# A change to a kernel

A Trainium2 kernel in raw Bass. Each change is traced through the code before it is run; then its result is given, and at the end why.

## The inputs

From the reference program:

~~~python
D_MODEL = 2048
BATCH = 1
SEQ = 256
DEPTH = 1
CHUNK = 64
N_META = 16
Q_BLOCK = 128
EPS = 1e-6
D_SSM = D_MODEL // 2
SSM_GROUP = 16
N_SSM_GROUPS = D_SSM // SSM_GROUP
SSM_STATE = 64
DT_MIN = 1e-3
DT_MAX = 1e-1
MLA_HEADS = 8
QK_NOPE = 128
QK_ROPE = 64
V_HEAD = 128
Q_LORA = 512
KV_LORA = 256
D_ATTN = MLA_HEADS * V_HEAD
ROPE_BASE = 10000.0
D_MIX = D_SSM + D_ATTN
D_IN = D_SSM + Q_LORA + KV_LORA + QK_ROPE
D_FF = 5504
CONV_W = 3
_first_inputs = first_inputs
_narrow_inputs = first_inputs
DEPTH_2 = 2
HEAD_DIM = 128
N_MIXERS = 4
HEADS_PER_MIXER = D_MODEL // HEAD_DIM // N_MIXERS
GROUP_WIDTH = HEADS_PER_MIXER * HEAD_DIM
MIX_WIDTH = N_MIXERS * GROUP_WIDTH
ROPE_THETA = 500000.0
ROPE_FRACTION = 4
NSA_KV_WIDTH = HEAD_DIM
NSA_CMP_BLOCK = 32
NSA_CMP_STRIDE = 16
NSA_CMP_HIDDEN = 256
NSA_SLC_BLOCK = 64
NSA_TOPK = 16
NSA_LOCAL_BLOCKS = 2
NSA_WINDOW = 512
DIFF_QK_DIM = HEAD_DIM // 2
D_FF_2 = 5632
CONV_WIDTH = 3
NEG_INF = -1e30
FORCE_SCORE = 1e9
def setup_inputs(seed=0):
    out = dict(first_inputs(seed))
    for name, value in second_inputs(seed + 1).items():
        if name != "x":
            out[name + "_2"] = value
    return out
def setup_inputs(seed=0):
    import zlib
    import numpy as np
    out = dict(_drawn_inputs(seed))
    spreads = {}
    factors = {'lam_re': 3.229,
     'norm_mix_pre_2': 8.0,
     'norm_mix_post_2': 8.0,
     'norm_mlp_pre_2': 8.0,
     'norm_mlp_post_2': 8.0,
     'nsa_pe_k_2': 8.0,
     'nsa_pe_v_2': 8.0,
     'nsa_cmp_k1_2': 8.0,
     'nsa_cmp_k2_2': 8.0,
     'nsa_cmp_v1_2': 8.0,
     'nsa_cmp_v2_2': 7.11,
     'fox_forget_bias_2': 8.0,
     'diff_lambda_2': 8.0,
     'diff_norm_2': 64.0,
     'mlp_conv_b_2': 28.234}
    for name, (base, spread) in spreads.items():
        noise = np.random.default_rng([zlib.crc32(name.encode()), seed]).standard_normal(out[name].shape)
        drawn = base * np.exp(spread * noise) if base else spread * noise
        out[name] = jnp.asarray(drawn.astype(out[name].dtype))
    for name, factor in factors.items():
        out[name] = (out[name] * factor).astype(out[name].dtype)
    return out
~~~

## The kernel

This version passes the check below. Parts that the changes do not touch are left out, as marked.

~~~python
import math
from contextlib import ExitStack
import concourse.bass as bass
import numpy as np
from concourse import mybir
F32 = mybir.dt.float32
F32R = mybir.dt.float32r
ALU = mybir.AluOpType
ACT = mybir.ActivationFunctionType
P = 128
D = 2048
DC = D // P
# ... lines 13 to 17 left out
T1 = META + SEQ
# ... lines 19 to 23 left out
QT1 = ((0, 80), (80, 128), (208, 64))
PAIRS = 32
J1 = T1 // 4
ANGLES = (1, 2, 3, 4, 8, 16, 32, 64, 128, 256)
SPANS = [(2 ** j, min(2 ** j, J1 - 2 ** j)) for j in range(7)]
S0 = 4
LATE = (2, 6, 10)
KEYS1 = (80, 208, 272)
# ... lines 32 to 41 left out
TOKW = 272
# ... lines 43 to 47 left out
        at = [slots + h for h in range(halves)]
# ... lines 49 to 84 left out
    at = 0
# ... lines 86 to 104 left out
TK = T1 - META + 2
# ... lines 106 to 112 left out
    at = 0
# ... lines 114 to 173 left out
    def at(self, name, shape, offset, dtype=F32):
        self.serial += 1
        return self.nc.alloc_sbuf_tensor_at(f"{name}_{self.serial}", shape, dtype, offset=self.base + offset)
R_RAW = 0
R_WHI = R_RAW + RAW * TILE * 4
R_X = R_WHI + RAW * TILE * 4
CH = T1 * 4
R_XN = R_X + 16 * CH
R_F = R_XN + 32 * CH
R_Y = R_F + 32 * CH
R_C = R_Y + 16 * CH
R_C_SIZE = NC2 * 4 + 64
R_V = R_C + (R_C_SIZE + 31) // 32 * 32
R_S = R_V + (max(NV1, NV2) * 4 + 31) // 32 * 32
R_END = 212864
def build(nc, ins, outs, dbg=None, upto=None):
    ctx = ExitStack()
    with ctx:
        b = Builder(nc, ctx)
        assert R_S + 24000 < R_END, (R_S, R_END)
        sem = lambda n: ctx.enter_context(nc.semaphore(n))
# ... lines 195 to 206 left out
        A = [ctx.enter_context(nc.psum_tensor(f"att{s}", [P, 512], F32)) for s in range(4)]
        stream = ins["stream"]
        class Phase:
# ... lines 210 to 216 left out
            def sem(self, name):
                s = nc.alloc_semaphore(f"{self.name}_{name}")
                self.sems.append(s)
                return s
# ... lines 221 to 231 left out
        xT = b.at("xT", [P, DC, T1], R_X)
# ... lines 233 to 236 left out
        u1 = b.at("u", [P, 16, T1], R_Y)
        cur = {"c": c1, "map": C1}
        def cst(name, n):
            return cur["c"][:, cur["map"][name]:cur["map"][name] + n]
# ... lines 241 to 247 stand in the diff
        kvl = b.at("kv_lo", [P, 2, T1], R_XN + 10 * CH, F32R)
        qn = b.at("q_nope", [P, 8, T1], R_XN + 12 * CH)
        qp = b.at("q_pe", [P, 4, T1], R_XN + 20 * CH)
        kn = b.at("k_nope", [P, 8, T1], R_XN + 24 * CH)
        by_cos_ = b.at("rope_a", [P, 2, T1], R_XN)
        by_sin_ = b.at("rope_b", [P, 2, T1], R_XN + 2 * CH)
# ... lines 254 to 260 stand in the diff
        tc_ = b.at("c_products", [P, 2, 4, 4, 16], R_S + 2048)
        lat = b.at("latent", [P, 7, T1], R_S + 4096)
        kr = b.at("k_rope", [P, T1], R_S + 12288)
        R_W = R_S + 12288 + CH
        rotated = b.at("rotated", [P, 2, 4, J1], R_W)
        scanned = b.at("scanned", [P, 2, 4, J1], R_W + 2 * CH)
        dec = b.at("decay", [P, 4, J1], R_W + 4 * CH)
        xs = b.at("states", [P, 2, 2, 4, J1 + 1], R_W + 5 * CH)
        R_W2 = R_W + 5 * CH + 64 * (J1 + 1)
        rstd0 = b.at("rstd_in", [P, T1], R_W2)
        rstd_q = b.at("rstd_qa", [P, T1], R_W2 + CH)
        sql = b.at("sq_latent", [P, 2, T1], R_W2 + 2 * CH)
# ... lines 273 to 280 stand in the diff
        tz = b.at("taps", [P, 2, 4, P], R_F + 16384)
        ub = [b.at("u_block", [P, BLK], at) for at in (R_F + 20480, R_W2 + 4 * CH)]
        vt = b.at("u_steps", [P, 8, 4, 16], R_F + 20480 + CH)
        vp = b.at("y_steps", [P, 4, P], R_F + 22528 + CH)
        braw = b.at("b_raw", [P, 2, PAIRS, 16], R_F + 24576 + CH)
# ... lines 286 to 297 left out
        NA = len(ANGLES)
        s5raw = b.at("s5_raw", [P, 96], R_Q)
        sm = b.at("s5_small", [P, 8, PAIRS], R_Q + 384)
        pt_ = b.at("power_tmp", [P, 4, PAIRS, 3], R_Q + 384 + 1024)
# ... lines 302 to 308 stand in the diff
        def rotations(eng, h, tmp, part, level, first=0, last=len(SPANS)):
            cos, sin = (tab[:, a, 16 * h:16 * h + 16, :] for a in range(2))
            if first == 0:
                eng.memset(cos[:, :, 0:1], 1.0)
                eng.memset(sin[:, :, 0:1], 0.0).then_inc(level, 1)
            for j in range(first, last):
                k, w = SPANS[j]
                eng.wait_ge(level, j + 1)
                eng.tensor_tensor(cos[:, :, k:k + w], cos[:, :, 0:w], turn(0, j, h, w), ALU.mult)
                eng.tensor_tensor(tmp[:, 0, :, 0:w], sin[:, :, 0:w], turn(1, j, h, w), ALU.mult)
                eng.tensor_tensor(sin[:, :, k:k + w], cos[:, :, 0:w], turn(1, j, h, w), ALU.mult)
                eng.tensor_tensor(tmp[:, 1, :, 0:w], sin[:, :, 0:w], turn(0, j, h, w), ALU.mult).then_inc(part, 1)
                eng.wait_ge(part, j + 1)
                eng.tensor_tensor(cos[:, :, k:k + w], cos[:, :, k:k + w], tmp[:, 0, :, 0:w], ALU.subtract)
                eng.tensor_tensor(sin[:, :, k:k + w], sin[:, :, k:k + w], tmp[:, 1, :, 0:w], ALU.add).then_inc(level, 1)
        units = [(h, i) for h in range(HEADS1) for i in range(3)]
        U = len(units)
        with Phase("front") as ph:
            (s5_in, v_in, c_in, c_rest, s5_rest, eps_set, dt_done, decay, mag_done, angles_done, sines, step, powers, early_to,
             early_part, zeroed, late_to, late_part, d_in, x_paired, c_neg, dec_done, c_part, c_done, bparted, x_done) = (ph.sem(k) for k in (
# ... lines 329 to 331 left out
            (x_high, x_low, x_squared, x_summed, rooted, inverted, l_squared, l_added, l_summed, l_high, l_low, made, by_cos,
             swapped, by_sin) = (ph.sem(k) for k in (
                 "x_high", "x_low", "x_squared", "x_summed", "rooted", "inverted", "l_squared", "l_added", "l_summed", "l_high",
                 "l_low", "made", "by_cos", "swapped", "by_sin"))
            (b_part, b_done, e_made, e_kept, b_turned, b_kept, shifted, t_done, v_turned, v_kept, ub_turned, ub_kept, fed, parts,
# ... lines 337 to 344 stand in the diff
            gain = lambda name, c: v1[:, V1[name] + c:V1[name] + c + 1]
            ident = lambda k: cst("ident", 128)[0:k, 0:k]
            pair = lambda c: slice(4 * c, 4 * c + 4)
            half = lambda g: slice(64 * g, 64 * g + 64)
            @ph.block.sync
            def _(sp):
# ... lines 351 to 372 left out
                sp.wait_ge(x_summed, 8)
# ... lines 374 to 380 left out
                sp.dma_start(xT[:, :, :], ins["hT"].rearrange("p (c t) -> p c t", c=DC)).then_inc(reloaded, 16)
                sp.wait_ge(reloaded, 16)
            @ph.block.gpsimd
            def _(pool):
# ... lines 385 to 397 stand in the diff
                    else:
                        pool.wait_ge(mag_done, 4)
# ... lines 400 to 425 left out
                def back(c):
# ... lines 427 to 434 left out
                        pool.wait_ge(read, c - 1)
                    pool.tensor_tensor(xs[:, c % 2, 0, :, 1:J1 + 1], back_[:, 0, :, :], back_[:, 1, :, :], ALU.subtract)
# ... lines 437 to 449 stand in the diff
                            x = lat[:, 0, :] if i == 0 else qp[:, i - 1, :]
                            pool.wait_ge(bank_free, USE0["q_b", 2] + 4)
                            if i >= 2:
                                pool.wait_ge(bank_free, USE0["rope", 0] + i - 1)
                            pool.tensor_tensor(by_cos_[:, i % 2, :], x, cst("cos", T1), ALU.mult).then_inc(by_cos, 1)
# ... lines 455 to 459 left out
            def _(pe):
# ... lines 461 to 464 left out
                def in_step(n, c):
                    at = slice(c * P, c * P + P)
                    return step3(bank(USE0["in", n])[:, 0:T1], whi[:, slot(n), at], wlo[:, slot(n), at], xh[:, c, :], xl[:, c, :],
# ... lines 468 to 474 stand in the diff
                    if c >= 2:
# ... lines 476 to 544 left out
                def side(n):
                    c, odd = divmod(n - S0, 2)
                    if odd:
                        if 0 <= c < 8:
                            turn_v(c)
                        if 0 <= c - 1 < 8:
                            readout(c - 1)
                        if 0 <= c < 8:
                            feed(c)
                    else:
                        if 0 <= c - 2 < 8:
                            turn_y(c - 2)
                        if 0 <= c < 8:
                            taps(c)
                            turn_b(c)
                            shift(c)
                            turn_u(c)
# ... lines 562 to 575 stand in the diff
                    pe.wait_ge(w_lo, n + 1)
                    if USE0["in", n] >= 4:
                        pe.wait_ge(bank_free, USE0["in", n] - 3)
                    for c in range(DC):
                        m = in_step(n, c)
                    m.then_inc(w_used, 1)
                    if n == 14:
# ... lines 583 to 585 left out
                        pe.matmul(bank(use)[:, 0:T1], cst("ones", 128), sql[:, 0, :], start=True, stop=True).then_inc(l_summed, 1)
                    side(n)
                for i in range(3):
# ... lines 589 to 601 left out
                    if i == 0:
# ... lines 603 to 605 left out
                        pe.matmul(bank(use)[:, 0:T1], cst("ones", 128), sql[:, 0, :], start=True, stop=True).then_inc(l_summed, 1)
# ... lines 607 to 646 left out
                def scores(u):
# ... lines 648 to 652 left out
                    if u >= 2:
                        pe.wait_ge(masked, u - 1)
                    pe.matmul(A[u % 2][0:nq, 0:nk], qn[:, h, q0:q0 + nq], kn[:, h, 0:nk], start=True, stop=False, skip_group_check=True)
                    pe.matmul(A[u % 2][0:nq, 0:nk], qp[rows, h // 2, q0:q0 + nq], kr[rows, 0:nk], start=False, stop=True,
                              skip_group_check=True).then_inc(scored, 1)
                def turn_p(u):
                    h, i = units[u]
                    nq = QT1[i][1]
# ... lines 661 to 672 stand in the diff
                    nq = QT1[i][1]
                    pe.wait_ge(copied, u + 1)
                    if u == 0:
                        pe.wait_ge(bank_free, UB)
                    if u >= 2:
                        pe.wait_ge(taken, u - 1)
# ... lines 679 to 681 left out
                    m.then_inc(valued, 1)
# ... lines 683 to 693 left out
            def _(act):
# ... lines 695 to 708 left out
                def keep_t(c):
                    act.wait_ge(shifted, c + 1)
                    if c == 0:
                        act.wait_ge(zeroed, 3)
# ... lines 713 to 738 left out
                def side(n):
                    c, odd = divmod(n - S0, 2)
                    if odd:
                        if 0 <= c < 8:
                            keep_ub(c)
                        if 0 <= c - 1 < 8:
                            keep_vp(c - 1)
                    else:
                        if 0 <= c - 2 < 6:
                            finish(c - 2)
                        if 0 <= c < 8:
                            keep_b(c)
                            keep_t(c)
                            keep_v(c)
# ... lines 753 to 760 left out
                act.wait_ge(v_in, 16)
                for c in range(DC):
# ... lines 763 to 778 stand in the diff
                for n in range(NB):
                    if n >= 1:
                        hi(n + 2)
                    i = n - 8
                    if 1 <= i < 5:
# ... lines 784 to 786 left out
                        act.activation(sql[:, min(i, 2) - 1, :], lat[:, i, :], ACT.Square).then_inc(l_squared, 1)
                    if n == 14:
# ... lines 789 to 793 left out
                        for e in range(2):
                            act.activation(sql[:, e, :], lat[:, 5 + e, :], ACT.Square).then_inc(l_squared, 1)
# ... lines 796 to 802 left out
                def weigh(u):
                    h, i = units[u]
                    nq, nk = QT1[i][1], KEYS1[i]
                    act.wait_ge(maxed, u + 1)
                    if u >= 3:
                        act.wait_ge(p_turned, u - 2)
                    act.activation(Pr[0:nq, u % 3, 0:nk], Sm[0:nq, u % 2, 0:nk], ACT.Exp, bias=st[0:nq, 1, u % 4:u % 4 + 1],
                                   accum_out=st[0:nq, 2, u % 4:u % 4 + 1]).then_inc(expd, 1)
                def copy_turned(u):
                    h, i = units[u]
                    nq = QT1[i][1]
                    act.wait_ge(p_turned, u + 1)
                    if u >= 2:
                        act.wait_ge(valued, u - 1)
# ... lines 817 to 828 left out
            def _(dve):
# ... lines 830 to 834 left out
                def lo(n):
                    wide = TILE if n < NB else PLAN1[n - NB][2]
                    dve.wait_ge(w_hi, n + 1)
                    dve.tensor_tensor(wlo[:, slot(n), 0:wide], raw[:, slot(n), 0:wide], whi[:, slot(n), 0:wide].bitcast(F32),
                                      ALU.subtract).then_inc(w_lo, 1)
# ... lines 840 to 860 left out
                def factors():
                    dve.wait_ge(sines, 1)
                    dve.wait_ge(mag_done, 4)
                    for a in range(2):
                        m = dve.tensor_tensor(pwc[:, a, :, :], mags[:, :, :].rearrange("p k q -> p q k"),
                                              trig[:, a, 0:4, :].rearrange("p k q -> p q k"), ALU.mult)
                    m.then_inc(powers, 1)
                    dve.wait_ge(powers, 1)
                    dve.tensor_tensor(DEN, lr_, lr_, ALU.mult)
                    link(dve.tensor_tensor(T_A, li_, li_, ALU.mult))
                    dve.tensor_scalar(T_B, pwc[:, 0, :, 0], -1.0, None, ALU.add)
                    link(dve.tensor_tensor(DEN, DEN, T_A, ALU.add))
                    link(dve.reciprocal(DEN, DEN))
                    dve.tensor_tensor(FR, T_B, lr_, ALU.mult)
                    link(dve.tensor_tensor(T_A, pwc[:, 1, :, 0], li_, ALU.mult))
                    link(dve.tensor_tensor(FR, FR, T_A, ALU.add))
                    dve.tensor_tensor(FI, pwc[:, 1, :, 0], lr_, ALU.mult)
                    link(dve.tensor_tensor(T_A, T_B, li_, ALU.mult))
                    link(dve.tensor_tensor(FI, FI, T_A, ALU.subtract))
                    dve.tensor_tensor(pwb[:, 0, :, 0], FR, DEN, ALU.mult).then_inc(powers, 1)
                    dve.tensor_tensor(pwb[:, 1, :, 0], FI, DEN, ALU.mult).then_inc(powers, 1)
                    dve.wait_ge(powers, 3)
                    f = lambda a: pwb[:, a, :, 0:1].to_broadcast([P, PAIRS, 3])
                    for k, (x, y) in enumerate(((0, 0), (1, 1), (0, 1), (1, 0))):
                        m = dve.tensor_tensor(pt_[:, k, :, :], pwc[:, y, :, 0:3], f(x), ALU.mult)
                    m.then_inc(powers, 1)
                    dve.wait_ge(powers, 4)
                    dve.tensor_tensor(pwb[:, 0, :, 1:4], pt_[:, 0, :, :], pt_[:, 1, :, :], ALU.subtract).then_inc(powers, 1)
                    dve.tensor_tensor(pwb[:, 1, :, 1:4], pt_[:, 2, :, :], pt_[:, 3, :, :], ALU.add).then_inc(powers, 1)
                def b_powers(c):
                    wide = lambda f: f.unsqueeze(3).to_broadcast([P, 4, 4, 16])
                    over = lambda f: f.unsqueeze(2).to_broadcast([P, 4, 4, 16])
                    br, bi = over(braw[:, 0, pair(c), :]), over(braw[:, 1, pair(c), :])
                    pr, pi = wide(pwb[:, 0, pair(c), :]), wide(pwb[:, 1, pair(c), :])
                    if c == 0:
                        dve.wait_ge(s5_rest, 32)
                        dve.wait_ge(zeroed, 4)
                        dve.wait_ge(powers, 6)
                    else:
                        dve.wait_ge(b_turned, 2 * c)
                        dve.wait_ge(e_made, c)
                    for part, (x, y, op) in enumerate(((br, bi, ALU.subtract), (bi, br, ALU.add))):
                        dve.tensor_tensor(tb_[:, 0, :, :, :], x, pr, ALU.mult)
                        dve.tensor_tensor(tb_[:, 1, :, :, :], y, pi, ALU.mult).then_inc(b_part, 1)
                        dve.wait_ge(b_part, 2 * c + part + 1)
                        for g in range(2):
                            m = dve.tensor_tensor(wpre[half(g), part, :, half(g)],
                                                  tb_[half(g), 0, :, :, :].rearrange("p q k c -> p q (k c)"),
                                                  tb_[half(g), 1, :, :, :].rearrange("p q k c -> p q (k c)"), op)
                        m.then_inc(b_done, 1)
                        dve.wait_ge(b_done, 2 * c + part + 1)
                def keep_taps(c):
                    dve.wait_ge(e_made, c + 1)
                    if c == 0:
                        dve.wait_ge(d_in, 16)
                    else:
                        dve.wait_ge(shifted, c)
                    dve.tensor_tensor(taps_[:, :], A[2][:, 0:64], dm[:, 64 * c:64 * c + 64], ALU.add).then_inc(e_kept, 1)
# ... lines 919 to 944 left out
                def side(n):
                    c, odd = divmod(n - S0, 2)
                    if odd:
                        if 0 <= c < 8:
                            states(c)
                    else:
                        if 0 <= c < 8:
                            keep_taps(c)
                        if 0 <= c < 7:
                            b_powers(c + 1)
                        if c - 2 in (6, 7):
                            copy_y(c - 2)
# ... lines 957 to 972 left out
                for c in range(DC):
                    dve.wait_ge(x_high, c + 1)
# ... lines 975 to 982 stand in the diff
                    if n >= 1:
                        lo(n + 2)
                    dve.wait_ge(w_used, n + 1)
                    if n == 0:
# ... lines 987 to 1003 stand in the diff
                        invert(rstd_q[:, :], 2)
# ... lines 1005 to 1020 left out
                for j in range(8):
                    dve.wait_ge(made, 13 + j)
                    dve.tensor_tensor(kn[:, j, :], bank(USE0["k_b", 0] + j)[:, 0:T1], rstd0[:, :], ALU.mult).then_inc(bank_free, 1)
                dve.wait_ge(swapped, 1)
                dve.tensor_copy(rstd_t[:, 0:3], bank(USE0["rstd_t", 0])[:, 0:3]).then_inc(bank_free, 1)
                for i in range(5):
                    dve.wait_ge(swapped, i + 2)
                    dve.tensor_tensor(by_sin_[:, i % 2, :], bank(USE0["rope", 0] + i)[:, 0:T1], cst("sin", T1), ALU.mult).then_inc(by_sin, 1)
# ... lines 1029 to 1034 left out
                side(18)
                for j in range(6):
                    dve.wait_ge(made, 21 + j)
                    if j == 0:
                        dve.wait_ge(c_done, 16)
# ... lines 1040 to 1047 stand in the diff
                    dve.wait_ge(scored, u + 1)
                    if u >= 2:
                        dve.wait_ge(expd, u - 1)
                    dve.tensor_tensor_reduce(Sm[0:nq, u % 2, 0:nk], A[u % 2][0:nq, 0:nk], cst(("mask0", "mask1", "zero")[i], nk)[0:nq],
                                             1.0, -3e38, ALU.add, ALU.max, st[0:nq, 0, u % 4:u % 4 + 1]).then_inc(masked, 1)
# ... lines 1053 to 1066 stand in the diff
                    dve.wait_ge(valued, u + 1)
                    if u == 0:
                        dve.wait_ge(x_done, 8)
                    dve.tensor_copy(u1[:, 8 + h, q0:q0 + nq], G[u % 2][:, 0:nq]).then_inc(taken, 1)
                for s in range(U + 4):
                    if s < U:
                        mask(s)
                    if 1 <= s < U + 1:
# ... lines 1075 to 1080 stand in the diff
        gp = b.at("g_pair", [P, 2, 8, TK], R_XN, F32R)
        xp1 = b.at("x_pair1", [P, 2, DC, TK], R_XN, F32R)
        op1 = b.at("out_pair1", [P, 2, DC, TK], R_F, F32R)
        fp1 = b.at("f_pair1", [P, 2, DC, T2], R_F, F32R)
        gate = b.at("gate", [P, 4, TK], R_S)
# ... lines 1086 to 1101 left out
        keep = slice(T1 - TK, T1)
        tail = slice(META, T1)
        last = len(PASSES1) - 1
        with Phase("back") as ph:
            (made, g_high, g_low, a_high, a_low, gated, z_done, s_high, s_low, a_squared, a_summed, squared, summed, x_done,
             x_high, x_low, x_squared, x_summed, rooted, inverted, parted, u_copied, u_added, u_scaled, ident, conv, acted,
             hid_done, f_high, f_low, halved, y_squared, gathered, y_summed, v_loaded) = (ph.sem(k) for k in (
# ... lines 1109 to 1134 left out
            def _(pe):
# ... lines 1136 to 1159 left out
                def sum_x(c):
                    pe.wait_ge(x_squared, c + 1)
                    pe.matmul(A[2][:, 0:TK], cst("ones", 128), sq1[:, c % 4, :], start=(c == 0), stop=(c == DC - 1)).then_inc(x_summed, 1)
# ... lines 1163 to 1337 left out
            def _(dve):
                def lo(n):
                    dve.wait_ge(w_hi, n + 1)
                    dve.tensor_tensor(wlo[:, slot(n), 0:wide_of(n)], raw[:, slot(n), 0:wide_of(n)],
                                      whi[:, slot(n), 0:wide_of(n)].bitcast(F32), ALU.subtract).then_inc(w_lo, 1)
# ... lines 1343 to 1452 left out
        cur.update(c=c2, map=C2)
# ... lines 1454 to 1460 left out
        R_B = R_S + 12288
# ... lines 1462 to 1476 left out
        v4c = b.at("v4_c", [P, 2, 512], R_B + 8192)
        rope_a = b.at("rope_a2", [P, 2, T2], R_B)
        rope_b = b.at("rope_b2", [P, 2, T2], R_B + 2048)
        hidh = b.at("cmp_hidden_hi", [P, 4, 128], R_B + 4096, F32R)
# ... lines 1481 to 1487 stand in the diff
        BW = 512 + 7 * CMPW
        tbh = b.at("blocks_hi", [P, 2, BW], R_F + 4096, F32R)
        kvc = b.at("kv_compress", [P, 2, T1], R_F + 4096 + 4992)
# ... lines 1491 to 1514 left out
        def half_units():
            causal = lambda i: cst("causal", 256)[:, (1 - i) * P:256]
            key_tiles = lambda i: [(0, P), (P, P)][:i + 1]
            units = []
            for h in range(4):
                for i in range(2):
                    nk = (i + 1) * P
# ... lines 1522 to 1528 left out
            for h in range(4):
                for i in range(2):
                    q = slice(i * P, (i + 1) * P)
                    nk = (i + 1) * P
# ... lines 1533 to 1540 left out
            for h in range(4):
                for i in range(2):
                    nk = (i + 1) * P
# ... lines 1544 to 1555 left out
        def layer(l):
            units = half_units()
# ... lines 1558 to 1574 left out
            n0 = N1 + l * N2
            u0 = U1 + l * USES2
# ... lines 1577 to 1589 stand in the diff
                     "x_low", "x_squared", "x_summed", "r_turned", "u_copied", "u_scaled", "ident", "conv", "acted", "hid_done",
                     "f_high", "f_low", "d_half", "halved", "v_loaded", "gathered"))
                c_loaded = ph.sem("c_loaded") if l == 0 else None
# ... lines 1593 to 1614 left out
                def _(pool):
# ... lines 1616 to 1625 left out
                    for c in range(14):
# ... lines 1627 to 1629 left out
                        pool.tensor_tensor(rope_a[:, c % 2, :], rope_in[c], cst(rope_of(c)[1], T2), ALU.mult).then_inc(by_cos, 1)
                    join(1)
                @ph.block.tensor
                def _(pe):
# ... lines 1634 to 1636 left out
                    def sum_x(c, e):
                        pe.wait_ge(x_squared, DC * e + c + 1)
                        pe.matmul(A[1][:, 0:T2], cst("ones", 128), sq[:, c % 4, :], start=(c == 0), stop=(c == DC - 1)).then_inc(x_summed, 1)
# ... lines 1640 to 1644 left out
                    def join(e):
# ... lines 1646 to 1652 left out
                        for c in range(DC):
                            pe.wait_ge(x_low, DC * e + c + 1)
# ... lines 1655 to 1672 left out
                    def turn_rope(c):
# ... lines 1674 to 1678 left out
                        pe.matmul(A[c % 2][:, 0:T2], cst(rope_of(c)[0], 128), rope_in[c], start=True, stop=True).then_inc(swapped, 1)
                    def scores(u):
# ... lines 1681 to 1689 left out
                        if u >= 2:
                            pe.wait_ge(masked, u - 1)
                        for j, (left, right, c0) in enumerate(x["scores"]):
                            m = pe.matmul(A[u % 2][:, c0:c0 + right.shape[-1]], left, right, start=(j == 0),
                                          stop=(j == len(x["scores"]) - 1), skip_group_check=True)
# ... lines 1695 to 1705 stand in the diff
                        pe.wait_ge(copied, u + 1)
                        if x["first"] and x["group"] >= 1:
                            pe.wait_ge(taken, x["group"])
                        for j, (k0, kn) in enumerate(x["keys"]):
                            m = pe.matmul(A[3][:, 0:P], x["values"][j], PT[0:kn, u % 2, j * P:(j + 1) * P],
                                          start=(x["first"] and j == 0), stop=(x["last"] and j == len(x["keys"]) - 1))
                        m.then_inc(valued, 1)
                    def stick(q):
# ... lines 1714 to 1721 left out
                        if 1 <= q < 5:
# ... lines 1723 to 1729 left out
                            pe.matmul(A[2][:, 256:STICK], cst("tri_ge", P), s[:, 256:STICK], start=True, stop=True).then_inc(z_sum, 1)
# ... lines 1731 to 1739 left out
                    def side(z):
                        if z is None:
                            return
                        if z < 6:
                            turn_rope(z)
                        if z == 8:
                            pe.wait_ge(lm, 1)
                            pe.matmul(A[2][:, 0:2], cst("ones", 128), lamb[:, 0:2], start=True, stop=True).then_inc(lm, 1)
                        if Z_ROPE <= z < Z_ROPE + 8:
                            turn_rope(z - Z_ROPE + 6)
                        s = z - Z_UNIT
                        if 0 <= s < U:
                            scores(s)
                        if 2 <= s < U + 2:
                            turn(s - 2)
                        if 3 <= s < U + 3:
                            value(s - 3)
                        n = z - Z_NORM
                        if 1 <= n < 5:
                            pe.wait_ge(squared, n)
                            if n >= 3:
                                pe.wait_ge(d_rooted, n - 2)
                            pe.matmul(A[n % 2][:, 0:T2], cst("ones", 128), sqd[:, n - 1, :], start=True, stop=True).then_inc(rms_sum, 1)
                        q, odd = divmod(z - Z_STICK, 2)
                        if odd and 0 <= q < 6:
                            stick(q)
# ... lines 1766 to 1772 left out
                    for n, (kind, k, wide, mid, end) in enumerate(PLAN2):
# ... lines 1774 to 1792 left out
                        elif kind in ("at", "bv", "cv", "dv"):
                            cols, per, nk = (TOKW, 7, (7, 7, 2)[k]) if kind == "at" else (512, 4, 4)
# ... lines 1795 to 1844 left out
                        elif kind == "w2":
                            if k == 0:
                                pe.wait_ge(z_low, 4)
                            for e in range(4):
                                pe.wait_ge(bank_free, u0 + use + e - 3)
                                for j in range(4):
                                    lo = (4 * e + j) * P
# ... lines 1852 to 1896 left out
                def _(act):
# ... lines 1898 to 1904 left out
                    def weigh(u):
                        x = units[u]
                        nk = x["nk"]
# ... lines 1908 to 1912 left out
                    def copy_turned(u):
# ... lines 1914 to 1917 left out
                        kn = x["keys"][0][1]
# ... lines 1919 to 1949 left out
                    def side(z):
# ... lines 1951 to 2064 left out
                def _(dve):
                    def lo(n):
                        if n0 + n >= n_all:
                            return
                        wide = wide_of(n)
                        dve.wait_ge(w_hi, n0 + n + 1)
                        dve.tensor_tensor(wlo[:, slot(n), 0:wide], raw[:, slot(n), 0:wide],
                                          whi[:, slot(n), 0:wide].bitcast(F32), ALU.subtract).then_inc(w_lo, 1)
# ... lines 2073 to 2116 left out
                    def mask(u):
                        x = units[u]
                        nk = x["nk"]
                        dve.wait_ge(scored, u + 1)
                        if u >= 2:
                            dve.wait_ge(expd, u - 1)
                        dve.tensor_tensor_reduce(Sm[:, u % 2, 0:nk], A[u % 2][:, 0:nk], x["mask"], -1.0, 3e38, ALU.add, ALU.min,
                                                 st[:, 0, u % 4:u % 4 + 1]).then_inc(masked, 1)
                    def weigh(u):
                        x = units[u]
                        r = st[:, 3, u % 4:u % 4 + 1]
                        dve.wait_ge(expd, u + 1)
                        dve.reciprocal(r, st[:, 2, u % 4:u % 4 + 1]).then_inc(inv, 1)
                        if x["factor"] is not None:
                            if u == first_of[0]:
                                dve.wait_ge(gated, 1)
                            if u < first_of[0]:
                                dve.wait_ge(lm, 5)
# ... lines 2135 to 2145 stand in the diff
                        if x["last"] and x["mixer"] != 3:
                            count += 1
                            hi_of[i] = count
                    def take(u):
# ... lines 2150 to 2153 left out
                        if x["mixer"] == 3:
                            dve.wait_ge(valued, u + 1)
                            dve.tensor_copy(od[:, x["h"], q], A[3][:, 0:P]).then_inc(taken, 1)
                            return
                        dve.wait_ge(taken_hi, hi_of[u])
                        at = (slice(None), 4 * x["mixer"] + x["h"], q)
                        dve.tensor_tensor(fl2[at], A[3][:, 0:P], fh2[at].bitcast(F32), ALU.subtract).then_inc(taken, 1)
                    def stick(q):
                        if q < 4:
# ... lines 2163 to 2170 left out
                            dve.tensor_tensor(s, s, cst("past", STICK), ALU.mult).then_inc(z_cut, 1)
                            if h >= 2:
                                dve.wait_ge(z_value, h - 1)
                            dve.tensor_tensor(zmask[:, h % 2, :], z, cst("past_neg", STICK), ALU.add).then_inc(z_masked, 1)
# ... lines 2175 to 2183 left out
                    def side(z):
# ... lines 2185 to 2518 left out
def constants():
    f = np.float32
    eye, ones = np.eye(P, dtype=f), np.ones((P, P), f)
    pos = np.arange(T1)
    chunk = np.where(pos < META, 0, 1 + (pos - META) // 64)
    inv = (f(1.0) / (f(10000.0) ** (np.arange(0, ROPE1, 2, dtype=f) / f(ROPE1)))).astype(f)
    cos, sin = _tables(pos, inv, 64)
    masks = []
    for (q0, nq), nk in list(zip(QT1, KEYS1))[:2]:
# ... lines 2528 to 2536 left out
    for rot, block in ((32, 128), (16, 64)):
        inv = (f(500000.0) ** (-np.arange(0, rot, 2, dtype=f) / f(rot))).astype(f)
# ... lines 2539 to 2569 left out
~~~

## The check

Each version is built for the chip and then run in the instruction-level simulator with its race detector on. The run must end, and the outputs must be finite and agree with the reference within bounds. A version can fail by a data race, a semaphore race, a deadlock, NaN or inf, wrong values, a read of memory that it has not written, or a refusal by the build. The simulator fills memory that was never written with NaN and refuses most reads of bytes that still belong to an earlier tile. The race detector takes semaphore waits and drains, with what follows from them, as order. Queue order serves between TensorE's matmuls and transposes, except in the row-tile case below; on another engine it does not order a compute instruction's write after an earlier compute instruction's read, whatever the distance. It also counts as data races, when nothing orders them, two engines on one PSUM bank and 32-partition quadrant, reads included; two matmuls from different row tiles of one tiling mode into one bank and quadrant; and two Pool instructions in which different Q7 cores both read or both write the same 16 partitions, the cores being counted from each operand's start partition. A wait on an engine's compute instruction covers its earlier compute instructions. Most reads of SBUF or PSUM bytes last written under another tensor's name are refused, padding included.

## Change 1, to the kernel above

~~~diff
--- before.py
+++ after.py
@@ -241,7 +241,7 @@
         NB = TILES1["w_in"] + TILES1["q_b"] + TILES1["kv_b"]
         UB = USES0
         BLK = 4 * J1
-        sq0 = b.at("sq0", [P, 8, T1], R_Y + 8 * CH)
+        sq0 = [b.at("sq0", [P, 8, T1], at) for at in (R_Y, R_S + 4096)]
         qah = b.at("qa_hi", [P, 4, T1], R_XN, F32R)
         qal = b.at("qa_lo", [P, 4, T1], R_XN + 4 * CH, F32R)
         kvh = b.at("kv_hi", [P, 2, T1], R_XN + 8 * CH, F32R)
@@ -254,7 +254,6 @@
         Sm = b.at("masked", [P, 2, T1], R_XN)
         Pr = b.at("probs", [P, 3, T1], R_XN + 2 * CH)
         PT = b.at("probs_t", [P, 2, 3 * 128], R_XN + 5 * CH)
-        dg = b.at("diag", [P, 2, 128], R_XN + 5 * CH + 3072)
         st = b.at("stats", [P, 4, 4], R_XN + 5 * CH + 4096)
         vv = b.at("values", [P, 3, 1024], R_S)
         tb_ = b.at("b_products", [P, 2, 4, 4, 16], R_S)
@@ -273,8 +272,8 @@
         assert R_W2 + 5 * CH <= R_END - 64
         rstd_t = b.at("rstd_kv_tok", [P, 4], R_V + NV1 * 4 + 24)
         mags = b.at("magnitudes", [P, 4, PAIRS], R_V + NV1 * 4 + 56)
-        tmp_early = b.at("table_tmp_early", [P, 2, 16, 32], R_W)
-        tmp_late = b.at("table_tmp_late", [P, 2, 16, 32], R_S + 4096)
+        tmp_early = b.at("table_tmp_early", [P, 2, 16, 32], R_S + 4096)
+        tmp_late = b.at("table_tmp_late", [P, 2, 16, 32], R_S + 4096 + 3 * CH)
         wpre = b.at("b_powers", [P, 2, 4, P], R_F)
         wbt = b.at("b_turned", [P, 2, 4, P], R_F + 4096)
         wc = b.at("c_powers", [P, 2, 2, 4, P], R_F + 8192)
@@ -302,7 +301,7 @@
         ang = b.at("angle", [P, NA * PAIRS], R_F)
         cnt = b.at("turns", [P, 2, NA * PAIRS], R_F + 2048)
         red = b.at("reduced", [P, 2, NA * PAIRS], R_F + 2048 + 4096)
-        trig = b.at("sines", [P, 2, NA, PAIRS], R_F + 2048 + 8192)
+        trig = b.at("sines", [P, 2, NA, PAIRS], R_W2 + CH)
         key_tiles = (((0, 80, 0),), ((0, 128, 0), (128, 80, 1)), ((0, 128, 0), (128, 16, 1), (144, 128, 2)))
         windows = (0, 128, T1 - 128)
         turn = lambda a, j, h, w: trig[:, a, 3 + j, 16 * h:16 * h + 16].unsqueeze(2).to_broadcast([P, 16, w])
@@ -337,8 +336,8 @@
              turned_, scan, read, vp_kept, y_turned, y_done, y_copied) = (ph.sem(k) for k in (
                  "b_part", "b_done", "e_made", "e_kept", "b_turned", "b_kept", "shifted", "t_done", "v_turned", "v_kept",
                  "ub_turned", "ub_kept", "fed", "parts", "turned", "scan", "read", "vp_kept", "y_turned", "y_done", "y_copied"))
-            (scored, masked, maxed, expd, inv, diag, p_turned, copied, valued, taken, reloaded) = (ph.sem(k) for k in (
-                "scored", "masked", "maxed", "expd", "inv", "diag", "p_turned", "copied", "valued", "taken", "reloaded"))
+            (scored, masked, maxed, expd, inv, normed, p_turned, copied, valued, taken, reloaded) = (ph.sem(k) for k in (
+                "scored", "masked", "maxed", "expd", "inv", "normed", "p_turned", "copied", "valued", "taken", "reloaded"))
             x_in = [ph.sem(f"x_in{k}") for k in range(4)]
             slot = lambda n: n % RAW
             bank = lambda use: G[use % 4]
@@ -385,13 +384,13 @@
                 pool.memset(xs[:, :, :, :, 0:1], 0.0).then_inc(zeroed, 1)
                 pool.memset(dec[:, :, 0:1], 0.0).then_inc(zeroed, 1)
                 pool.memset(tz[:, :, :, :], 0.0).then_inc(zeroed, 1)
+                pool.wait_ge(sines, 1)
+                pool.memset(wpre[:, :, :, :], 0.0).then_inc(zeroed, 1)
                 for k in range(8):
                     pool.wait_ge(x_squared, 2 * k + 2)
-                    pool.tensor_tensor(sq0[:, 2 * k % 8, :], sq0[:, 2 * k % 8, :], sq0[:, (2 * k + 1) % 8, :], ALU.add).then_inc(x_paired, 1)
+                    pool.tensor_tensor(sq0[k // 4][:, 2 * k % 8, :], sq0[k // 4][:, 2 * k % 8, :], sq0[k // 4][:, 2 * k % 8 + 1, :], ALU.add).then_inc(x_paired, 1)
                 pool.wait_ge(s5_rest, 32)
                 pool.tensor_scalar(craw[:, 1, :, :], craw[:, 1, :, :], -1.0, None, ALU.mult).then_inc(c_neg, 1)
-                pool.wait_ge(sines, 1)
-                pool.memset(wpre[:, :, :, :], 0.0).then_inc(zeroed, 1)
                 def decay_of(c):
                     if c >= 1:
                         pool.wait_ge(scan, 2 * c)
@@ -437,13 +436,13 @@
                     pool.tensor_tensor(xs[:, c % 2, 1, :, 1:J1 + 1], back_[:, 2, :, :], back_[:, 3, :, :], ALU.add).then_inc(x_done, 1)
                 decay_of(0)
                 pool.wait_ge(x_low, DC)
-                rotations(pool, 1, tmp_late, late_part, late_to)
-                pool.wait_ge(early_to, len(SPANS) + 1)
+                pool.wait_ge(x_summed, 8)
+                rotations(pool, 0, tmp_early, early_part, early_to)
                 pool.memset(wc[:, :, :, :, :], 0.0).then_inc(zeroed, 1)
                 pool.wait_ge(zeroed, 5)
                 c_powers(0)
                 for c in range(8):
-                    if c == 7:
+                    if c == 6:
                         pool.wait_ge(made, 12)
                         pool.wait_ge(c_rest, 16)
                         for i in range(5):
@@ -468,7 +467,7 @@
                                  c == 0, c == DC - 1)
                 def sum_x(c):
                     pe.wait_ge(x_paired, c + 1)
-                    pe.matmul(A[0][:, 0:T1], cst("ones", 128), sq0[:, 2 * c % 8, :], start=(c == 0), stop=(c == 7)).then_inc(x_summed, 1)
+                    pe.matmul(A[0][:, 0:T1], cst("ones", 128), sq0[c // 4][:, 2 * c % 8, :], start=(c == 0), stop=(c == 7)).then_inc(x_summed, 1)
                 def taps(c):
                     pe.wait_ge(b_done, 2 * c + 2)
                     pe.wait_ge(c_neg, 1)
@@ -562,14 +561,17 @@
                 pe.wait_ge(c_in, 16)
                 for n in range(2):
                     pe.wait_ge(w_lo, n + 1)
-                for c in range(DC):
+                    for c in range(8):
+                        pe.wait_ge(x_low, c + 1)
+                        in_step(n, c)
+                for c in range(8, DC):
                     pe.wait_ge(x_low, c + 1)
                     for n in range(2):
                         m = in_step(n, c)
                         if c == DC - 1:
                             m.then_inc(w_used, 1)
-                    if c >= 5 and c % 2:
-                        sum_x(c // 2 - 2)
+                    if c < 14:
+                        sum_x(c - 8)
                 sum_x(6)
                 sum_x(7)
                 for n in range(2, 15):
@@ -661,12 +663,11 @@
                     if u == 0:
                         pe.wait_ge(vp_kept, 7)
                         pe.wait_ge(ub_kept, 8)
-                    pe.wait_ge(diag, u + 1)
+                    pe.wait_ge(normed, u + 1)
                     if u >= 2:
                         pe.wait_ge(copied, u - 1)
                     for j, (k0, n, _) in enumerate(key_tiles[i]):
-                        m = pe.matmul(A[2 + u % 2][0:n, j * 128:j * 128 + nq], Pr[0:nq, u % 3, k0:k0 + n], dg[0:nq, u % 2, 0:nq],
-                                      start=True, stop=True)
+                        m = pe.transpose(A[2 + u % 2][0:n, j * 128:j * 128 + nq], Pr[0:nq, u % 3, k0:k0 + n], ident(nq))
                     m.then_inc(p_turned, 1)
                 def value(u):
                     h, i = units[u]
@@ -763,16 +764,15 @@
                     if c % 4 == 0:
                         act.wait_ge(x_in[c // 4], 16)
                     act.activation(xh[:, c, :], xT[:, c, :], ACT.Copy, scale=gain("mix", c)).then_inc(x_high, 1)
-                    if c >= 8 and c % 2 == 0:
-                        act.wait_ge(x_summed, c // 2 - 3)
-                    act.activation(sq0[:, c % 8, :], xT[:, c, :], ACT.Square).then_inc(x_squared, 1)
+                    act.activation(sq0[c // 8][:, c % 8, :], xT[:, c, :], ACT.Square).then_inc(x_squared, 1)
                     if c == 3:
                         hi(0)
+                        act.wait_ge(angles_done, 1)
+                        act.activation(trig[:, :, :, :].rearrange("p a m q -> p (a m q)"), red[:, :, :].rearrange("p a n -> p (a n)"),
+                                       ACT.Sin).then_inc(sines, 1)
+                    if c == 7:
                         hi(1)
                 hi(2)
-                act.wait_ge(angles_done, 1)
-                act.activation(trig[:, :, :, :].rearrange("p a m q -> p (a m q)"), red[:, :, :].rearrange("p a n -> p (a n)"),
-                               ACT.Sin).then_inc(sines, 1)
                 act.wait_ge(x_summed, 8)
                 act.wait_ge(eps_set, 1)
                 root(rstd0[:, :], A[0], D)
@@ -975,8 +975,12 @@
                     low(xl[:, c, :], xT[:, c, :], gain("mix", c), xh[:, c, :]).then_inc(x_low, 1)
                     if c == 3:
                         lo(0)
+                    if c == 7:
                         lo(1)
+                    if c == 11:
+                        factors()
                 lo(2)
+                b_powers(0)
                 invert(rstd0[:, :], 1)
                 dve.wait_ge(x_squared, DC)
                 for n in range(15):
@@ -987,17 +991,17 @@
                         dve.wait_ge(inverted, 1)
                     dst = u1[:, n, :] if n < 8 else lat[:, n - 8, :]
                     dve.tensor_tensor(dst, bank(USE0["in", n])[:, 0:T1], rstd0[:, :], ALU.mult).then_inc(bank_free, 1)
-                    if n == 1:
-                        factors()
-                        b_powers(0)
-                    if 2 <= n < 6:
-                        rotations(dve, 0, tmp_early, early_part, early_to, (0, 4, 5, 6)[n - 2], (4, 5, 6, 7)[n - 2])
                     if 11 <= n <= 13:
                         add_squares(n - 9)
                     if n == 14:
+                        keep_taps(5)
                         for c in range(4):
                             latent(c)
-                    side(n)
+                        b_powers(6)
+                    else:
+                        side(n)
+                    if 5 <= n < 9:
+                        rotations(dve, 1, tmp_late, late_part, late_to, (0, 4, 5, 6)[n - 5], (4, 5, 6, 7)[n - 5])
                 for i in range(3):
                     lo(17 + i)
                     if i == 0:
@@ -1040,8 +1044,6 @@
                     dve.tensor_scalar(vv[:, j // 2, (j % 2) * 512:(j % 2) * 512 + 512], bank(USE0["v_b", 0] + j)[:, :],
                                       rstd_t[:, j // 2:j // 2 + 1], None, ALU.mult).then_inc(bank_free, 1)
                 side(19)
-                lo(20)
-                lo(21)
                 def mask(u):
                     h, i = units[u]
                     nq, nk = QT1[i][1], KEYS1[i]
@@ -1053,14 +1055,13 @@
                     dve.wait_ge(masked, u + 1)
                     dve.tensor_scalar(st[0:nq, 1, u % 4:u % 4 + 1], st[0:nq, 0, u % 4:u % 4 + 1], -1.0, None, ALU.mult).then_inc(maxed, 1)
                 def weigh(u):
-                    nq = QT1[units[u][1]][1]
+                    i = units[u][1]
+                    nq, nk = QT1[i][1], KEYS1[i]
                     r = st[0:nq, 3, u % 4:u % 4 + 1]
                     dve.wait_ge(expd, u + 1)
                     dve.reciprocal(r, st[0:nq, 2, u % 4:u % 4 + 1]).then_inc(inv, 1)
                     dve.wait_ge(inv, u + 1)
-                    if u >= 2:
-                        dve.wait_ge(p_turned, u - 1)
-                    dve.tensor_scalar(dg[0:nq, u % 2, 0:nq], cst("ident", nq)[0:nq], r, None, ALU.mult).then_inc(diag, 1)
+                    dve.tensor_scalar(Pr[0:nq, u % 3, 0:nk], Pr[0:nq, u % 3, 0:nk], r, None, ALU.mult).then_inc(normed, 1)
                 def out(u):
                     h, i = units[u]
                     q0, nq = QT1[i]
@@ -1075,6 +1076,8 @@
                         weigh(s - 1)
                     if s >= 4:
                         out(s - 4)
+                    if s in (12, 18):
+                        lo(20 + s // 18)
                     if s in LATE:
                         side(20 + LATE.index(s))
         v2 = b.at("vec2", [P, NV2], R_V)
@@ -1481,7 +1484,6 @@
         hidl = b.at("cmp_hidden_lo", [P, 4, 128], R_B + 6144, F32R)
         hidg = b.at("cmp_hidden", [CMPW, 2, 256], R_B + 8192)
         Pr = b.at("probs2", [P, 3, T2], R_B + 12288)
-        dg = b.at("diag2", [P, 2, 128], R_B + 15360)
         absz = b.at("abs_z", [P, 2, STICK], R_B)
         soft = b.at("softplus", [P, 2, STICK], R_B + 3072)
         zmask = b.at("z_masked", [P, 2, STICK], R_B + 6144)
@@ -1577,13 +1579,13 @@
             n_all = N1 + LAYERS * N2
             with Phase(f"layer{l}") as ph:
                 (swapped, by_cos, by_sin, added, padded, summed, high, low, gated, fx, fe, fl_, lm, hidden, hidden_t,
-                 hidden_hi, hidden_lo, scored, masked, expd, inv, diag, turned, copied, valued, taken_hi, taken, squared,
+                 hidden_hi, hidden_lo, scored, masked, expd, inv, normed, turned, copied, valued, taken_hi, taken, squared,
                  rms_sum, d_rooted, chain, d_high, d_low, part_done, z_scored, z_abs, z_log, z_plus, z_cut, z_masked, z_sum, z_arg,
                  z_weigh, z_value, z_high, z_low, y_squared, y_summed, rooted, inverted, scaled, joined, x_high, x_low,
                  x_squared, x_summed, r_turned, u_copied, u_scaled, ident, conv, acted, hid_done, f_high, f_low, d_half,
                  halved, v_loaded, gathered) = (ph.sem(k) for k in (
                      "swapped", "by_cos", "by_sin", "added", "padded", "summed", "high", "low", "gated", "fx", "fe", "fl", "lm",
-                     "hidden", "hidden_t", "hidden_hi", "hidden_lo", "scored", "masked", "expd", "inv", "diag", "turned",
+                     "hidden", "hidden_t", "hidden_hi", "hidden_lo", "scored", "masked", "expd", "inv", "normed", "turned",
                      "copied", "valued", "taken_hi", "taken", "squared", "rms_sum", "d_rooted", "chain", "d_high", "d_low",
                      "part_done", "z_scored", "z_abs", "z_log", "z_plus", "z_cut", "z_masked", "z_sum", "z_arg", "z_weigh",
                      "z_value", "z_high", "z_low", "y_squared", "y_summed", "rooted", "inverted", "scaled", "joined", "x_high",
@@ -1695,11 +1697,11 @@
                         m.then_inc(scored, 1)
                     def turn(u):
                         x = units[u]
-                        pe.wait_ge(diag, u + 1)
+                        pe.wait_ge(normed, u + 1)
                         if u >= 1:
                             pe.wait_ge(copied, u)
                         for j, (k0, kn) in enumerate(x["keys"]):
-                            m = pe.matmul(A[2][0:kn, j * P:(j + 1) * P], Pr[:, u % 3, k0:k0 + kn], dg[:, u % 2, :], start=True, stop=True)
+                            m = pe.transpose(A[2][0:kn, j * P:(j + 1) * P], Pr[:, u % 3, k0:k0 + kn], cst("ident", P))
                         m.then_inc(turned, 1)
                     def value(u):
                         x = units[u]
@@ -2135,11 +2137,9 @@
                             dve.wait_ge(inv, at_recip[u] - 1)
                             dve.tensor_tensor(r, r, x["factor"], ALU.mult).then_inc(inv, 1)
                         dve.wait_ge(inv, at_recip[u])
-                        if u >= 2:
-                            dve.wait_ge(turned, u - 1)
                         keep = x.get("valid")
-                        dve.tensor_scalar(dg[:, u % 2, :], cst("ident", P), r, keep, ALU.mult,
-                                          *([ALU.mult] if keep is not None else [])).then_inc(diag, 1)
+                        dve.tensor_scalar(Pr[:, u % 3, 0:x["nk"]], Pr[:, u % 3, 0:x["nk"]], r, keep, ALU.mult,
+                                          *([ALU.mult] if keep is not None else [])).then_inc(normed, 1)
                     hi_of = [None] * U
                     count = 0
                     for i, x in enumerate(units):
~~~

### Trace

1. Inventory.
- `sq0` becomes two 8-chunk buffers, at R_Y and R_S+4096. `dg` and its buffers go.
- `tmp_early` moves to R_S+4096, `tmp_late` to R_S+7360, `trig` to R_W2+CH.
- Semaphore `diag` becomes `normed` in the front and in the layers.
- Pool: the `wpre` memset moves ahead of the pairing loop. Rotations h=0 replace h=1, with a wait on `x_summed` 8. The rope block runs at c==6.
- PE: the first two w_in tiles are reordered, and `sum_x` is at c 8..13 and after. Transposes replace the diag matmuls.
- ACT: no `x_summed` wait in the squares; Sin at c==3; `hi(1)` at c==7.
- DVE: `lo(1)` at c==7, `factors()` at c==11, `b_powers(0)` after `lo(2)`, rotations h=1 at n=5..8, side(14) split, `lo(20)`/`lo(21)` at s=12, 18, Pr scaled in place.

2. Bytes. CH = 1088. `sq0[1]` is R_S+4096..12800. `tb_` and `tc_` end at R_S+4096, and R_W is R_S+13376. It overlaps `lat` and the start of `kr`, both written later. `tmp_early` is 4096..8192, `tmp_late` 7360..11456. `trig` is 2560 bytes, R_W2+1088..3648, over `rstd_q` and part of `sql`, below `ub[1]` at R_W2+4352.

3. Squares. Does anything reuse a square slot early? Sixteen squares fill sixteen slots, so none is reused. For k=4, Pool adds `sq0[1]` slots 0 and 1 after `x_squared` 10. `sum_x(4)` reads `sq0[1][:, 0, :]` after `x_paired` 5. For k=7 the slots are 6 and 7. The indices agree.

4. PE start. n=0 waits `w_lo` 1 and `x_low` 1..8. DVE gives `lo(0)` at c==3 and `lo(1)` at c==7, neither needing PE. Sums 0..5 come at c=8..13, then 6 and 7: eight in all. Each in-bank starts at c==0 and stops at c==15. A[0] has its own group. No cycle.

5. Sin at c==3. Who fills `angles_done`? That line is left out. The old Sin already preceded root; any producer standing before the DVE x loop is free of later x chunks. Pool now waits `sines` before pairing, and the ACT Sin needs nothing from the pairing. `wpre` (R_F..4096) overlays `ang` and `cnt`, whose use ends before Sin. It is the fourth `zeroed` increment as before, so `b_powers(0)` and `keep_t` count the same.

6. `factors()` at c==11 waits `sines` and `mag_done` 4, neither behind DVE's later x chunks so far as shown. Pool lost `pool.wait_ge(early_to, ...)`, which used to place `c_powers(0)` after `factors()`. Is `pwc` still ordered? Pool keeps `pool.wait_ge(x_low, DC)`; the sixteenth `low` is issued by DVE after `factors()`, and a wait covers earlier instructions of that engine. Ordered. The wait's other duty, freeing old `trig` under `wc`, vanishes as `trig` has left R_F. The memset of `wc` meets the last 512 bytes of `red` (to R_F+8704), read by the Sin that Pool has waited on.

7. Where `pwc`, `pwb`, `tab` and R_Q lie is left out. `out(0)` waits `x_done` 8 before writing `u1[8]`, which suggests S5 data in the upper half of R_Y; `sq0` has left that half. Old code wrote u1[0] and u1[1] before `factors()` read the small arrays, so those are not in the first two chunks. For the rest of `sq0[0]` the printed lines give no clash.

8. `sq0[0]` against `u1[0]`: DVE writes u1[0] after `w_used` 1. PE increments that at c=15, after sums 0..5, and sums 0..3 are the readers of `sq0[0]`. The Pool reads precede them by `x_paired`.

9. `tmp_early` over `sq0[1]`: Pool waits `x_summed` 8, so PE's reads are over; x_low 16 and its own wait on x_squared 16 free xT.

10. `tmp_early` and `tmp_late` share R_S+7360..8192, one on Pool and one on DVE. DVE starts rotations h=1 after side(5), which runs states(0). States(0) needs table half 0; its wait is left out. In the old code DVE wrote that half itself just before, and the checker needs a wait or an explicit drain for a read after write, so a wait for `early_to` 8 likely stands there or on that path. It covers Pool's last read of the temporary.

11. `tmp_early` over lat[0..3]: DVE writes lat[0] at n=8 after `w_used` 9. PE reaches n=8 after side(7), which does readout(0), dependent on Pool's states after the rotations. `tmp_late` begins at lat[3], written at n=11, after the rotations at n=8 and after DVE's own `b_done` waits in side(10)'s b_powers(4), which cover them.

12. `trig` last read: DVE, n=8. ACT writes `sql` first at i=1 from lat[1], produced by DVE at n=9, later in DVE order. `rstd_q` comes later still. Late tables are complete at n=8; states(4) is at n=13. `SPANS` split 0-4, 4-5, 5-6, 6-7 covers all seven.

13. Side(14) is c=5 even: keep_taps(5), b_powers(6), and copy_y not due (c-2=3). The split keeps both, in order.

14. Rope at Pool c==6: could it block itself? The block needs `made` 12, q_b copies, and DVE's rope products, which follow side(17). Side(17) holds PE readout(5) and DVE states(6). `x_done` 6 comes from iteration 5. decay_of(0) and c_powers(0) stand before the loop and eight passes follow, so iteration 5 likely makes those of 6. The four loop lines are left out, but this arrangement fits the prologue. Readout(6) and states(7) are at side(19), after rope. DVE's v_b waits `c_done` 16; c_powers(7) runs after rope, and rope needs nothing from v_b. No cycle.

15. Attention, front. Pr[u%3] is written by ACT, which waits `p_turned` u-2 for u>=3; DVE waits `expd` u+1 and then `inv`, scales 0:nk, and increments `normed`; PE waits it. u=0: 80 keys by 80 rows. u=23: i=2, nq=64, nk=272, tiles 128, 16, 128. Output [n, nq] in A[3], ident 64. The transpose computes in.T @ identity with equal fp32 types, so it is legal into PSUM.

16. Removed `p_turned` u-1 on DVE protected `dg` only? The r slot u%4 is rewritten at u+4 after `expd` u+5. ACT there waited `p_turned` u+2, and PE's turn(u+1) followed `normed` u+2, covering the read at u. Closed.

17. Layers: r and keep are per query row, which is Pr's partition, so scaling Pr equals scaling by the diagonal. PE's old reads of Pr had to be inside what ACT wrote, 0:nk. ACT's wait on `turned` before reusing Pr is left out, but the old PE read needed it too. The A[2] transposes overwrite as `start=True` did.

18. `lo(20)` at s=12 and `lo(21)` at s=18 (18//18=1): U=24, so both run. `hi(21)` comes from ACT's n=19, before attention. Nothing printed in the front needs `w_lo` 21.

19. Weighing: no printed line yields a fault. The riskiest access is the shared bytes of the two rotation temporaries, closed by the table dependency in states(0). For c_powers, the `x_low` 16 wait closes the lost order. Residual risk lies in the unseen R_Q placement and Pool loop lines. The forecast is a pass.

Verdict before the run: it passes the check (chance of passing: 77 in 100).

### Result

The version passed the check. It also gave the right result on a Trainium2 chip.

## Why change 1 passed

A near version failed with a data race:

~~~text
RaceCondition: Single-core race (core 0)
WRITE(table_tmp_late_42_90) without proper synchronization with prior op READ(table_tmp_early_41_89) which is Pool instruction #57, but this WRITE is only synchronized with Pool instructions through #18.
Prior Instruction I-256 :  PL TensorTensor out=[dt.float32@rotation_table_55_103_set+2208:[[4352, 128], [68, 16], [1, 32]]] in=[dt.float32@rotation_table_55_103_set+2208:[[4352, 128], [68, 16], [1, 32]], dt.float32@table_tmp_early_41_89_set+512:[[1024, 128], [1, 512]]] op=AluOpType.add  update:S[front_early_to]++1
[cut]
~~~

From that version to this one:

~~~diff
--- before.py
+++ after.py
@@ -992,6 +992,4 @@
                     dst = u1[:, n, :] if n < 8 else lat[:, n - 8, :]
                     dve.tensor_tensor(dst, bank(USE0["in", n])[:, 0:T1], rstd0[:, :], ALU.mult).then_inc(bank_free, 1)
-                    if 5 <= n < 9:
-                        rotations(dve, 1, tmp_late, late_part, late_to, (0, 4, 5, 6)[n - 5], (4, 5, 6, 7)[n - 5])
                     if 11 <= n <= 13:
                         add_squares(n - 9)
@@ -1003,4 +1001,6 @@
                     else:
                         side(n)
+                    if 5 <= n < 9:
+                        rotations(dve, 1, tmp_late, late_part, late_to, (0, 4, 5, 6)[n - 5], (4, 5, 6, 7)[n - 5])
                 for i in range(3):
                     lo(17 + i)
~~~

`tmp_early` has 2·16·32·4 = 4096 bytes, R_S+4096 to R_S+8192. `tmp_late` starts three CH (3264 bytes) later, at R_S+7360, so 832 bytes are shared. Pool uses the first for half 0, DVE the second for half 1.

In the passing version the rotations of half 1 stand after `side(n)`. At n=5, `divmod(1, 2)` gives c=0, odd, so `states(0)` comes first. It needs the table of half 0, which Pool now makes. Its own wait is not printed, but the read of Pool's result requires one, likely on `early_to` reaching 8. That wait covers Pool's last add, the last reader of `tmp_early`.

The near version ran the same call before `side(n)`. The message names a write of `table_tmp_late` against a read of `table_tmp_early` by Pool #57, an add from offset 512 (bytes R_S+6144 to 8192) that increments `front_early_to`. The write was ordered only behind Pool #18. The waits DVE had met by then did not reach the end of Pool's rotations.

The deciding rule is the checker's: a semaphore wait, with what follows from it, must order accesses by two engines to the same bytes when at least one of them is a write. The Trainium skill's overview likewise calls unsynced concurrent access to the same memory a real hazard. The near version was not run on a chip.

The trace in hindsight. The forecast was right. Step 10 decided it: it found the shared bytes R_S+7360 to 8192, placed the half 1 rotations after side(5), and tied their safety to the wait that the half 0 table needs in states(0). The near version confirms this, since moving that call alone ahead of side(5) brings the race.

Step 10 inferred a left-out wait. Step 7 left the R_Q placement open, step 14 rebuilt left-out loop lines of Pool, step 17 assumed a left-out wait on `turned`, and step 18 took `hi(21)` at n=19 from an unprinted count. The pass shows that none of these places failed in this version, though it does not show the missing lines themselves.

To carry over. When work moves to another engine and two scratch buffers share bytes, find the wait that orders the second buffer's first write after the first buffer's last read. Check that it stands ahead of that write in the writer's own program, not one call later.
